# A change to a kernel

A Trainium2 kernel in raw Bass. Each change is traced through the code before it is run; then its result is given, and at the end why.

## The inputs

From the reference program:

~~~python
D_MODEL = 1024
BATCH = 1
SEQ = 512
DEPTH = 1
HEAD_DIM = 64
RWKV_HEADS = 16
RWKV_DIM = RWKV_HEADS * HEAD_DIM
DECAY_LORA = 64
AAA_LORA = 64
GATE_LORA = 160
GN_EPS = HEAD_DIM * 1e-5
RWKV_IN = 3 * RWKV_DIM + DECAY_LORA + AAA_LORA + GATE_LORA
DIL_GROUPS = ((128, 1), (512, 4), (2048, 16))
HEADS_PER_GROUP = 4
ATTN_HEADS = 3 * HEADS_PER_GROUP
ATTN_DIM = ATTN_HEADS * HEAD_DIM
ATTN_OUT_DIM = HEADS_PER_GROUP * HEAD_DIM
IN_SPLITS = (RWKV_DIM, RWKV_DIM, RWKV_DIM, DECAY_LORA, AAA_LORA, GATE_LORA,
             ATTN_DIM, ATTN_DIM, ATTN_DIM, D_MODEL, D_MODEL)
N_IN = RWKV_IN + 3 * ATTN_DIM + 2 * D_MODEL
MEM_LEN = 256
XATTN_HEADS = 4
XATTN_HEAD_DIM = D_MODEL // XATTN_HEADS
FFN_DIM = 4 * D_MODEL
NORM_EPS = 1e-6
DEPTH_2 = 2
F_WIDTH = D_MODEL
F_GROUP_DIM = 128
F_GROUPS = F_WIDTH // F_GROUP_DIM
RET_HEADS = 4
RET_DK = D_MODEL // RET_HEADS
RET_DV = D_MODEL // RET_HEADS
RET_QK = RET_HEADS * RET_DK
RET_V = RET_HEADS * RET_DV
CHUNK = 128
N_MOD = 6
def setup_inputs(seed=0):
    out = dict(first_inputs(seed))
    for name, value in second_inputs(seed + 1).items():
        if name != "x":
            out[name + "_2"] = value
    return out
def setup_inputs(seed=0):
    import zlib
    import numpy as np
    out = dict(_drawn_inputs(seed))
    spreads = {}
    factors = {'norm_mix_g': 3.945,
     'w2': 3.452,
     'a0': 4.133,
     'k_k': 5.35,
     'k_a': 3.173,
     'gn_w': 8.0,
     'gn_b': 8.0,
     'norm_x_g': 8.0,
     'norm_mem_g': 8.0,
     'norm_ffn_g': 3.089,
     'norm1_g_2': 7.319,
     'norm2_g_2': 6.045,
     'conv_b_2': 6.457,
     'final_g_2': 2.843}
    for name, (base, spread) in spreads.items():
        noise = np.random.default_rng([zlib.crc32(name.encode()), seed]).standard_normal(out[name].shape)
        drawn = base * np.exp(spread * noise) if base else spread * noise
        out[name] = __import__('jax').numpy.asarray(drawn.astype(out[name].dtype))
    for name, factor in factors.items():
        out[name] = (out[name] * factor).astype(out[name].dtype)
    return out
~~~

## The kernel

This version passes the check below. Parts that the changes do not touch are left out, as marked.

~~~python
from contextlib import ExitStack
import numpy as np
import concourse.bass as bass
from concourse import mybir
P = 128
F32 = mybir.dt.float32
F32R = mybir.dt.float32r
ALU = mybir.AluOpType
ACT = mybir.ActivationFunctionType
AX_X = mybir.AxisListType.X
D = 1024
S = 512
M = 256
KT = D // P
TC = S // P
CH = 64
NC = S // CH
PAIRS = 8
# ... lines 19 to 27 left out
ARENA = 20128
UNIT = 1024
# ... lines 30 to 55 left out
class Plan:
# ... lines 57 to 61 left out
    def plain(self, name, weight, layer, col, n, row=0, k=KT, src="A1"):
        start, per = len(self.tiles), UNIT // P
# ... lines 64 to 84 left out
        for which, j in order:
# ... lines 86 to 91 left out
    def token_major(self, name, weight, layer, col, cols, token_tiles, src="A1"):
        start = len(self.tiles)
        for c0 in range(0, cols, 512):
            w = min(512, cols - c0)
            per = UNIT // w
            us = [self.unit("rows", weight, layer, per * P * q, col + c0, w, per) for q in range(KT // per)]
            for t in range(token_tiles):
                self.tiles.append(dict(blocks=[(us[i // per], w * (i % per), i) for i in range(KT)], src=src,
                                       rows=True, width=w, token=t, col=c0))
# ... lines 101 to 103 left out
            self.tiles[t]["bank"] = BANKS - 1
    def place(self):
        on, uses, nxt = {}, [0] * BANKS, 0
# ... lines 107 to 113 left out
    def split(self, name, buf, n, free_after, but=0):
# ... lines 115 to 137 left out
        p.tiles[t]["bank"] = j % (BANKS - 1)
# ... lines 139 to 151 left out
        p.tiles[t]["bank"] = 2 + j % 2
    p.split_halves("n_ffn", "A1", "x_q")
    before = "x_out"
# ... lines 155 to 158 left out
        before = f"down{c}"
# ... lines 160 to 174 left out
        before = f"ret_out{l}"
# ... lines 176 to 184 left out
def build_program(nc, plan, ap, out):
# ... lines 186 to 200 left out
    with ctx:
# ... lines 202 to 204 left out
        def sem(name):
            if name not in sems:
                sems[name] = ctx.enter_context(nc.semaphore(name))
            return sems[name]
# ... lines 209 to 211 left out
        with nc.sbuf_tensor("arena2", [P, 2 * KT * S], F32) as arena2:
            pass
        acts = {"A2": sb("act2", [P, 2, KT, S], F32R), "A1": sb("act1", [P, 2, KT, S], F32R)}
        with nc.sbuf_tensor("relu", [P, 2, S], F32) as RELU:
            pass
        acts["YA"] = sb("act_attn", [P, 2, 2, S], F32R)
# ... lines 218 to 220 left out
        with nc.sbuf_tensor("squares_r", [P, TC, 256], F32R) as squares_r:
# ... lines 222 to 227 left out
        with nc.sbuf_tensor("arena_r", [P, ARENA], F32R) as arena_r:
            pass
        arena = sb("arena", [P, ARENA])
        psum = ctx.enter_context(nc.psum_tensor("bank", [P, 8, 512], F32))
        banks = [psum[:, i, :] for i in range(8)]
        free_at = [0]
        def take(*shape):
            n = 1
            for x in shape:
                n *= x
            a = arena[:, free_at[0]:free_at[0] + n]
            free_at[0] += n
            assert free_at[0] <= ARENA, (free_at[0], ARENA)
            if len(shape) == 2:
                return a.rearrange("p (a b) -> p a b", b=shape[1])
            if len(shape) == 3:
                return a.rearrange("p (a b c) -> p a b c", b=shape[1], c=shape[2])
            return a
# ... lines 246 to 249 left out
        ident, ones, heads, centring, strict, incl, ident_c, reset, quads = (
            tab(n) for n in ("ident", "ones", "heads", "centre", "strict", "incl", "ident_c", "reset", "quads"))
# ... lines 252 to 255 left out
        base = free_at[0]
        free_at[0] = 0
        RAW = take(2, 520)
        LORA = take(S)
        GD = take(2, S)
        LW_DA, LW_G = take(P), take(2, P)
        R, K, V = (take(S) for _ in range(3))
        ATT_AT = free_at[0]
        SW, W, WI, WX, A_, KK, YC, BO0 = (take(S) for _ in range(8))
        DIFF, RK, CS = square_sum[:], squares[:, 0, :], squares[:, 1, :]
        AR0 = take(NC, 2, CH)
        GATES_AT = free_at[0]
        HC = NC // 2
        free_at[0] += 4 * S
        TRI, LAB, LAK = (take(HC, 2, CH) for _ in range(3))
        PX, TRIT = (take(NC, CH) for _ in range(2))
        AZ = take(NC, 2, CH)
# ... lines 273 to 278 stand in the diff
        MCX = take(NC, P)
        BK, KK_, NP_, SC_ = (take(NC, CH) for _ in range(4))
        free_at[0] = 5 * KT * S // 4 + 3 * S
        YT, YSQ, BO1 = (take(S) for _ in range(3))
# ... lines 283 to 288 stand in the diff
        PT = take(2 * 1280)
# ... lines 290 to 292 left out
        free_at[0] = GATES_AT
        GATES = take(KT, S)
        YB = take(KT, S)
        MEM = take(KT, M)
        free_at[0] = base
# ... lines 298 to 303 left out
        assert free_at[0] <= GATES_AT + KT * S
        free_at[0] = base
# ... lines 306 to 308 left out
        free_at[0] = base
# ... lines 310 to 321 left out
        assert free_at[0] <= base + 4 * UNIT + ADA * P
        free_at[0] = base
        COS = reset
        SIN = take(S)
        RET_AT = free_at[0]
# ... lines 327 to 330 left out
        RQ_LO, RK_LO = (arena_r[:, RET_AT + 2 * S * i:RET_AT + 2 * S * (i + 1)].rearrange("p (a s) -> p a s", s=S)
                        for i in range(2))
        RV_LO = arena_r[:, RET_AT + 4 * S:RET_AT + 6 * S].rearrange("p (a b) -> p a b", b=256)
        RP_LO = arena_r[:, RET_AT + 6 * S:RET_AT + 10 * S].rearrange("p (a s) -> p a s", s=S)
# ... lines 335 to 339 left out
        RQ_HI, RK_HI = acts["YA"][:, 0], acts["YA"][:, 1]
        RV_HI = squares_r[:, :, :]
        RP_HI = acts["A2"][:, :, KT - 2:KT, :]
        free_at[0] = base
        FRAW = take(2, 528)
        CONV = take(2, 2, S)
        y_scratch = nc.dram_tensor("y_scratch", (PAIRS - 1, P, S), F32).ap()
# ... lines 347 to 360 left out
        def bank_of(t):
            return tiles[t]["bank"]
# ... lines 363 to 365 left out
            for t in tiles[stages[stage][1] - 1]["on"].values():
# ... lines 367 to 370 left out
        NOW = list(range(stages["qk1"][0], stages["v1"][1])), list(range(stages["lora"][0], stages["rkv0"][1]))
# ... lines 372 to 406 left out
        for p in range(PAIRS):
            for name, e in STEPS:
                if name != "zz" or p + 1 < PAIRS:
# ... lines 410 to 424 left out
            return x.rearrange("p (d r) s -> p r d s", r=2)
# ... lines 426 to 436 stand in the diff
            SIDE_AT[key] = n
# ... lines 438 to 440 left out
        def side_made(eng, name, p):
            eng.wait_ge(sem("side_made"), sum(1 for n, _ in SIDE[:SIDE_AT[name, p] + 1] if n != "kb"))
        def rsqrt(n):
            return stats[:, n % 2, :]
        def beside(p):
            if p + 2 < PAIRS:
                return list(range(*stages[f"rkv{p + 2}"]))
            t = stages["gate_a"][0] + 4 * (p + 2 - PAIRS)
            return list(range(t, t + 4))
        NORMS = ["mix", "mem", "x", "ffn", "final", "n2_0", "n1_1", "n2_1", "out"]
# ... lines 451 to 462 left out
        def half_cols(h):
            return slice(W2 * h, W2 * (h + 1))
# ... lines 465 to 473 left out
        for p in range(PAIRS):
            last = stages[f"rkv{p + 1}"][1] - 1 if p + 1 < PAIRS else stages["gate_a"][0] + 3
            REQUESTS += [(last, 2 * TC)] * (p > 0) + [(last, 2 * TC, 3)] * (p + 1 < PAIRS)
# ... lines 477 to 488 left out
        def _(sp):
            first_up = min(u for u, _, _ in tiles[stages["up0"][0]]["blocks"])
            for u in range(n_units):
# ... lines 492 to 500 left out
                if u == 3:
                    sp.dma_start(table[:, 256:TTOTAL], ap["table"][:, 256:TTOTAL]).then_inc(sem("ld_masks"), 16)
# ... lines 503 to 513 left out
        def _(pool):
            done = [0]
            def low_weights(end):
                for u in range(done[0], min(end, n_units)):
# ... lines 518 to 523 left out
                    for c in range(0, UNIT, UNIT // 4):
                        cols = slice(c, c + UNIT // 4)
                        ins = nc.gpsimd.tensor_tensor(w_lo[:, k, cols], w_raw[:, u % RAWS, cols], w_hi[:, k, cols].bitcast(F32),
# ... lines 527 to 545 left out
        def _(pe):
            seen = {"low": 0, "weights": 0}
            def tile(t, first_conv, n=S, only=None, half=None, norm=None, scaled=True):
                T = tiles[t]
# ... lines 550 to 557 left out
                for i, (u, col, k) in enumerate(T["blocks"]):
# ... lines 559 to 572 left out
                    first, last = i == 0, i == len(T["blocks"]) - 1
# ... lines 574 to 595 left out
            def sum_last(name, n=S):
# ... lines 597 to 600 left out
                for c in range(n // P):
                    cols = slice(c * P, (c + 1) * P)
# ... lines 603 to 605 left out
                for c in range(n // P):
                    cols = slice(c * P, (c + 1) * P)
# ... lines 608 to 637 left out
            def spread_half(norm, h):
                if norm == "final":
                    pe.wait_ge(sem("both_inverses"), h + 1)
                spread(banks[7 if h else 4], W2, first=TC // 2 if norm == "final" else 0)
            def closing(name, split, norm, first=0, behind=lambda t: None):
                t0, t1 = stages[name]
                for t in range(t0 + first, t1 - TAIL):
# ... lines 645 to 665 left out
                        if h == 0 and k == 5:
                            spread_half(norm, 1)
# ... lines 668 to 683 stand in the diff
                                              rsqrt(r)[:, at:at + 1].to_broadcast([P, w]), ident,
                                              start=True, stop=True)
# ... lines 686 to 702 left out
            def gated_stage(name, one, other, done=0):
                for t in range(stages[name][0] + done, stages[name][1]):
# ... lines 705 to 729 left out
            def scores(it):
# ... lines 731 to 739 left out
                for g in range(3):
                    tl = 6 * m + g
                    k0 = max(0, c - 1) * P if g == 0 else 0
                    for e, rows in enumerate((slice(0, 64), slice(64, P))):
                        mm = nc.tensor.matmul(banks[4 * (1 - e) + g][:, 0:(c + 1) * P - k0], QK[rows, tl, c * P:(c + 1) * P],
                                              QK[rows, 3 + tl, k0:(c + 1) * P], start=True, stop=True)
# ... lines 746 to 749 left out
            def turn(it):
                pe.wait_ge(sem("att_p"), it + 1)
                pe.wait_ge(sem("att_scored"), min(it + 2, 2 * TC))
                for b, at, w in turned_banks(it):
                    for n in range(at, at + w, P):
                        e, k = divmod(n, att_width(it))
                        mm = nc.tensor.transpose(banks[b][:, n - at:n - at + P], SCS[it % 2][:, e, k:k + P], ident)
# ... lines 757 to 792 left out
            pe.wait_ge(sem("ld_masks"), 16)
# ... lines 794 to 815 left out
            def turned(name, p, src):
                o = start_group(name, p)
                for d in range(NC // 2):
                    mm = nc.tensor.transpose(o[:, 0, P * d:P * (d + 1)], src[:, P * d:P * (d + 1)], ident)
                mm.then_inc(sem("rw_made"), 1)
            def turned_a(p):
                o = start_group("tA", p)
                for c in range(NC):
                    for rows in HALVES:
                        mm = nc.tensor.matmul(o[rows, 0, CH * c:CH * (c + 1)], ARs[p % 2][rows, c, 0, :], ident_c[rows],
                                              start=True, stop=True)
                mm.then_inc(sem("rw_made"), 1)
            def centred_values(p):
                o = start_group("tV", p)
                for d in range(NC // 2):
                    cols = slice(P * d, P * (d + 1))
                    mm = nc.tensor.matmul(o[:, 0, cols], V[:, cols], centring, start=True, stop=True)
                mm.then_inc(sem("rw_made"), 1)
            def next_rates(p):
                o = start_group("zz", p)
                pe.wait_ge(sem("lw_landed"), 16 * (p + 2))
                for h, rows in enumerate(HALVES):
                    mm = nc.tensor.matmul(o[:, h, :], LW_DA[rows, :], LORA[rows, :], start=True, stop=True)
                mm.then_inc(sem("rw_made"), 1)
            def values_inside(o, p):
                for d in range(NC // 2):
                    for h in range(2):
                        for rows in HALVES:
                            nc.tensor.matmul(o[rows, h, CH * d:CH * (d + 1)], RBB[rows, d, 2 * h, :], TAZ[rows, d, h, CH:P],
                                             start=d == 0, stop=False, skip_group_check=True)
                        for r, rows in enumerate(HALVES):
                            mm = nc.tensor.matmul(o[rows, h, CH * d:CH * (d + 1)], MRK[rows, d, h, :], VT_[rows, d, h, :],
                                                  start=False, stop=2 * d + r == 0, skip_group_check=True)
                mm.then_inc(sem("rw_inside"), 1)
            def values_of_states(o, p):
                for d in range(NC // 2):
                    for h, from_rows in enumerate(HALVES):
                        for r, rows in enumerate(HALVES):
                            c = 2 * d + r
                            if c:
                                mm = nc.tensor.matmul(o[rows, h, CH * d:CH * (d + 1)], ARs[p % 2][from_rows, c, 1, :],
# ... lines 857 to 862 left out
            def side(name, p):
                if (name, p) not in SIDE_AT:
                    return
                b = banks[7]
                side_free(pe, name, p)
                head_of_row = heads[:, 0:P:CH]
                if name == "zw":
                    pe.wait_ge(sem("lw_landed"), 16 * (p + 1))
                    mm = nc.tensor.matmul(b[:], LW_DA[0:64, :], LORA[0:64, :], start=True, stop=True)
# ... lines 872 to 880 stand in the diff
                        for r, rows in enumerate(HALVES):
                            mm = nc.tensor.matmul(b[rows, 2 * c:2 * c + 2], RK[:, P * c + CH * r:P * c + CH * (r + 1)],
                                                  head_of_row, start=True, stop=True)
                elif name == "kb":
# ... lines 885 to 892 stand in the diff
                    for d in range(NC // 2):
                        mm = nc.tensor.transpose(b[:, P * d:P * (d + 1)], YT[:, P * d:P * (d + 1)], ident)
                mm.then_inc(sem("side_made"), 1)
# ... lines 896 to 899 left out
            side("zw", 0)
            next_blocks(1, range(0, 2))
            side("za", 0)
            next_blocks(1, range(2, KT))
            side("ks", 0)
# ... lines 905 to 911 stand in the diff
                while piece[0] < min(end, KT * len(filler)):
                    tile(filler[piece[0] // KT], n_mix, only=piece[0] % KT)
                    piece[0] += 1
            for p in range(PAIRS):
# ... lines 916 to 919 left out
                more = p + 1 < PAIRS
                def ahead_side(name):
                    if more:
                        side(name, p + 1)
                    else:
                        pieces(1)
                def of(x, a=None, b=None):
                    return lambda rows, d, h: x[rows, d, h, a:b]
                def left(rows, c):
                    return TRIT[rows, c, :]
# ... lines 930 to 933 left out
                def raised(l):
                    emptied(pe, f"P{l}", p)
                    emptied(pe, f"X{l - 1}", p)
                    to_tokens(f"D{l}", p, left, lambda rows, c: PX[rows, c, :])
# ... lines 938 to 945 left out
                to_tokens("aB", p, lambda rows, c: AR[rows, c, 0, :], lambda rows, c: BK[rows, c, :])
                pe.wait_ge(sem("rw_ar"), p + 1)
                to_tokens("bM", p, lambda rows, c: BK[rows, c, :], lambda rows, c: AR[rows, c, :, :], P)
# ... lines 949 to 954 stand in the diff
                below(1)
                pe.wait_ge(sem("rw_kx"), p + 1)
                to_tokens("kM", p, lambda rows, c: KK_[rows, c, :], lambda rows, c: AR[rows, c, :, :], P)
# ... lines 958 to 965 left out
                if more:
# ... lines 967 to 973 left out
                side("ty", p - 1)
# ... lines 975 to 995 left out
                ahead_side("ks")
# ... lines 997 to 999 left out
                side("zg", p - 1)
# ... lines 1001 to 1003 left out
                to_tokens("TAX", p, left, lambda rows, c: AZ[rows, c, :, :], P)
                ahead_side("kb")
# ... lines 1006 to 1009 left out
                to_heads("N", p, (lambda rows, d, h: RBB[rows, d, 2 * h + 1, :], of(TAZ, CH, P)), (of(KT_), of(VT_)))
                emptied(pe, "tB", p)
# ... lines 1012 to 1018 stand in the diff
                pieces(1)
# ... lines 1020 to 1036 left out
            emptied(pe, "Y", PAIRS - 1)
            for i in range(3):
                tile(t0 + i, splits["y_attn"][0])
            side("ty", PAIRS - 1)
            tile(t0 + 3, splits["y_attn"][0])
            tile(t0 + 4, splits["y_attn"][0])
            side("zg", PAIRS - 1)
# ... lines 1044 to 1047 left out
            for i, t in enumerate(range(*stages["mix_out"])):
                for k in range(KT):
                    if i == 4 and k == 4:
                        sum_last("mem", M)
# ... lines 1052 to 1268 left out
        def _(act):
            ahead = [0]
            counts = {}
            def done(ins, signal, wait=False):
                counts[signal] = counts.get(signal, 0) + 1
                ins.then_inc(sem(signal), 1)
                if wait:
                    act.wait_ge(sem(signal), counts[signal])
            def follow(t):
                T = tiles[t]
                again = T["rows"] and tiles[t + 1]["blocks"][0][0] == T["blocks"][0][0]
# ... lines 1280 to 1283 left out
            def cast_to(last):
                while ahead[0] <= last:
# ... lines 1286 to 1289 left out
                    nc.scalar.copy(w_hi[:, k, :], w_raw[:, u % RAWS, :]).then_inc(sem("w_high"), 1)
                    ahead[0] += 1
            def take_tile(t, dst, n=S, func=ACT.Copy, scale=1.0, b0=0):
                if t not in NOW[0] and t not in NOW[1] and not tiles[t]["rows"]:
# ... lines 1294 to 1384 left out
            def take_operand(t):
                half = int(t >= stages["qk1"][0])
                j, T = t - stages[f"qk{half}"][0], tiles[t]
                if T["rows"]:
# ... lines 1389 to 1394 left out
            act.dma_start(LW_G, ap["lora_w"][0, :, 1:3, :]).then_inc(sem("lw_g_landed"), 16)
# ... lines 1396 to 1399 left out
            def take_slot(it, part):
                for t in slot_tiles(it, part):
                    first = KT * (NOW[0] + NOW[1]).index(t)
                    if t < stages["lora"][0]:
                        if tiles[t]["rows"]:
                            cast_to(units_until(first + 5))
                        take_operand(t)
                    else:
                        to_raw(t, t - stages["lora"][0])
                    cast_to(units_until(first + KT - 1))
# ... lines 1410 to 1412 left out
            def turned_out(it):
# ... lines 1414 to 1416 left out
                for b, at, w in turned_banks(it):
                    ins = nc.scalar.copy(PT[:, at:at + w], banks[b][:, 0:w])
                done(ins, "att_turned")
            for it in range(2 * TC):
# ... lines 1421 to 1427 left out
                done(ins, "att_exp")
# ... lines 1429 to 1434 left out
            done(nc.scalar.activation(LORA[0:64, :], LORA[0:64, :], ACT.Tanh), "lora_ready")
            turned_out(2 * TC - 1)
            for i in range(2):
                done(nc.scalar.activation(GD[:, i, :], GD[:, i, :], ACT.Sigmoid), "lora_ready")
# ... lines 1439 to 1444 left out
            def key_squares(p):
                act.wait_ge(sem("rw_kk"), p + 1)
                done(nc.scalar.activation(RK, KK, ACT.Square), "rw_kk_sq")
            def decays(p, i):
# ... lines 1449 to 1454 stand in the diff
            key_squares(0)
            follow(stages["rkv1"][0] + 1)
            for i in range(3):
                decays(0, i)
# ... lines 1459 to 1464 stand in the diff
                    if p:
                        made(act, "zz", p - 1)
                    else:
                        side_made(act, "za", 0)
# ... lines 1469 to 1485 left out
                gates = [] if p + 2 < PAIRS else list(enumerate(nxt, 4 * (p + 2 - PAIRS)))
# ... lines 1487 to 1490 left out
                turned("tV", VT_)
# ... lines 1492 to 1497 stand in the diff
                follow(nxt[0])
# ... lines 1499 to 1501 left out
                if more:
                    decays(p + 1, 0)
                copied("Z", by_head(AZ[:, :, 1, :]), in_columns("Z", p, CH))
                if more:
                    decays(p + 1, 1)
                solved(4)
                if more:
                    key_squares(p + 1)
                copied("tA", AZ[:, :, 0, :], one_bank("tA").rearrange("p (c s) -> p c s", s=CH))
                if more:
# ... lines 1512 to 1518 left out
                if p:
                    act.wait_ge(sem("y_out"), p)
                    act.dma_start(y_scratch[p - 1], YO[:, (p - 1) % 2, :]).then_inc(sem(f"y_stored{(p - 1) % 2}"), 16)
                    act.dma_start(LW_G, ap["lora_w"][p, :, 1:3, :]).then_inc(sem("lw_g_landed"), 16)
                if gates:
# ... lines 1524 to 1529 stand in the diff
                copied("Y", by_token(YT.rearrange("p (d h s) -> p d h s", h=2, s=CH)), in_columns("Y", p, CH))
                if gates:
                    gate(2)
                    gate(3)
# ... lines 1534 to 1539 stand in the diff
            act.dma_start(MEM, ap["mem"]).then_inc(sem("ld_mem"), 16)
            for t in range(*stages["attn_out"]):
                follow(t)
            q = splits["y_rwkv"][0]
            for j, t in enumerate(range(*stages["gate_r"])):
                evacuated(act, stages["attn_out"][0] + j)
                take_tile(t, GATES[:, j, :], func=ACT.Sigmoid)
                high(q + j)
            act.dma_start(H, ap["x"]).then_inc(sem("ld_x"), 16)
            def gates(t_gates):
                for t in t_gates:
                    i = counts.get("gate_ready", 0)
                    if i >= 2:
# ... lines 1553 to 1565 left out
            act.wait_ge(sem("ld_mem"), 16)
            q = splits["n_mem"][0]
            for i, t in enumerate(range(*stages["mix_out"])):
                follow(t)
                for j in range(2 * (i % 4), 2 * (i % 4) + 2):
                    if i < 4:
                        square("mem", j, MEM[:, j, :], M)
# ... lines 1573 to 1580 left out
            def take_memory(t):
                T = tiles[t]
# ... lines 1583 to 1601 left out
            for hd in range(XH):
                for c in range(TC):
                    act.wait_ge(sem("x_max"), TC * hd + c - c % 2 + 2)
                    done(nc.scalar.activation(XP[:, c, :], banks[4 + c // 2][:, M * (c % 2):M * (c % 2 + 1)], ACT.Exp,
# ... lines 1606 to 1613 left out
                for m in range(2):
                    ins = nc.scalar.copy(XPT[:, m, :], banks[m][:])
                done(ins, "x_turned")
# ... lines 1617 to 1644 left out
            for l in range(LAYERS):
                act.dma_start(DFT, ap["dft"]).then_inc(sem("fourier_tables"), 16)
                high_halves(f"n1_{l}", f"n1_{l}" if l else "final", f"fourier_in{l}", shifts_of(l, 0))
                if l == 0:
                    act.wait_ge(sem("residual_spread"), 1)
                    nc.scalar.copy(square_sum[:], banks[6][:]).then_inc(sem("residual_copied"), 1)
# ... lines 1651 to 1676 left out
                done(nc.scalar.copy(NYQUIST[0:KT, 0:HALF_WAVES], banks[4][0:KT, 0:HALF_WAVES]), "f_last_rows", wait=True)
# ... lines 1678 to 1686 left out
                def take_values(hd):
# ... lines 1688 to 1690 left out
                    for t in range(t0, t0 + TC):
# ... lines 1692 to 1695 left out
                        done(nc.scalar.activation(RV[:, c, :], src, ACT.Copy, scale=-1.0 / 256,
                                                  accum_out=ret_shift[:, c:c + 1]), "ret_meant", wait=True)
# ... lines 1698 to 1778 left out
        def _(dve):
            counts = {}
            V_ = nc.vector
            def do(ins, signal="vector_step", value=None):
                if value is None:
                    value = counts[signal] = counts.get(signal, 0) + 1
                ins.then_inc(sem(signal), 1)
                dve.wait_ge(sem(signal), value)
# ... lines 1787 to 1863 left out
            def add_half(name, j, h, scale):
# ... lines 1865 to 1870 left out
                ins = (V_.tensor_tensor(x, x, y, ALU.add) if scale is None else
# ... lines 1872 to 1936 left out
                do(V_.scalar_tensor_tensor(acts["A2"][:, 1, j, :], H[:, j, :], prm("g_mix", j),
                                           acts["A2"][:, 0, j, :].bitcast(F32), ALU.mult, ALU.subtract), "x_low")
# ... lines 1939 to 1958 left out
            do(V_.tensor_scalar(half_bias, prm("w0", 0, 16), 0.5, None, ALU.mult), "rw_zeroed")
# ... lines 1960 to 1965 left out
                do(V_.scalar_tensor_tensor(dst, DIFF, prm("mu", mu), RAW[:, i % 2, 8:8 + S], ALU.mult, ALU.add), "shift_done")
# ... lines 1967 to 1984 left out
            dve.wait_ge(sem("ld_masks"), 16)
# ... lines 1986 to 2024 left out
            def mask(m):
                return m.unsqueeze(1).unsqueeze(1).to_broadcast([P, 2, 4, CH])
# ... lines 2027 to 2030 left out
            def decay_sums(p):
                if not p:
                    dve.wait_ge(sem("side_emptied"), SIDE_AT["zw", 0] + 1)
# ... lines 2034 to 2038 left out
            def sums_before(p):
                do(V_.tensor_tensor(WX, CS, SW, ALU.subtract), "rw_cs")
            def key_statistic(p):
                side_made(dve, "ks", p)
# ... lines 2043 to 2045 left out
                do(V_.tensor_scalar(rsqrt(r), banks[7][:, 0:8], 1e-24, None, ALU.max), "stats_ready")
                side_emptied(V_.memset(spare, 0.0), "ks", p)
            def half_rates(p):
                if not p:
                    dve.wait_ge(sem("side_emptied"), SIDE_AT["za", 0] + 1)
# ... lines 2051 to 2057 left out
            def receptances(p):
                do(V_.scalar_tensor_tensor(RK, R, prm("r_k", p), K, ALU.mult, ALU.mult), "rw_rk")
            def unit_keys(p):
                spread_out()
                side_emptied(V_.tensor_tensor(KK, KK, banks[7][:], ALU.mult), "kb", p)
# ... lines 2063 to 2074 left out
                dve.wait_ge(sem("rw_w"), 3 * p + 2)
                do(V_.tensor_tensor(KK_, by_chunk(K), by_chunk(WI), ALU.mult), "rw_kx")
# ... lines 2077 to 2082 stand in the diff
            def square_sums(p):
                dve.wait_ge(sem("rw_ysq"), p + 1)
# ... lines 2085 to 2087 left out
            def normalise(p):
# ... lines 2089 to 2092 left out
                do(V_.tensor_tensor(y, y, rsqrt(r - 1).unsqueeze(2).to_broadcast([P, 8, CH]), ALU.mult), "spread", r)
            def scale_back(p, dst=YC):
                side_made(dve, "ty", p)
                side_emptied(V_.scalar_tensor_tensor(dst, banks[7][:], prm("gn_w", p), BOs[p % 2], ALU.mult, ALU.add),
                             "ty", p)
            def finish(p, src=YC):
                if p >= 2:
                    dve.wait_ge(sem(f"y_stored{p % 2}"), 16 * (p // 2))
                side_made(dve, "zg", p)
                side_emptied(V_.scalar_tensor_tensor(YO[:, p % 2, :], src, prm("gn_b", p), banks[7][:], ALU.add, ALU.mult),
                             "zg", p)
                do(V_.memset(spare, 0.0), "y_out" if p + 1 < PAIRS else "tmp_ready")
# ... lines 2105 to 2108 left out
            low(q_attn + 1)
            key_statistic(0)
# ... lines 2111 to 2117 stand in the diff
            decayed_b(0)
# ... lines 2119 to 2125 stand in the diff
                def strictly(name, dst):
                    made(dve, name, p)
# ... lines 2128 to 2144 left out
                def scanned(c):
# ... lines 2146 to 2148 left out
                    else:
                        dve.wait_ge(sem("rw_stepped"), p * (NC - 3) + c)
# ... lines 2151 to 2156 stand in the diff
                do(V_.tensor_tensor(triangle, in_columns("aB", p, CH), mask(level[:, 0, :]), ALU.mult))
                do(V_.tensor_tensor(triangle, triangle, mask(ident_c), ALU.add), "rw_emptied_v")
# ... lines 2159 to 2165 left out
                raised(1)
                if more:
# ... lines 2168 to 2179 stand in the diff
                if p:
                    scale_back(p - 1)
                raised(3)
                if more:
                    running_sums(p + 1)
                below(4)
                if more:
# ... lines 2187 to 2189 left out
                if more:
# ... lines 2191 to 2193 left out
                if more:
                    pair_difference(p + 1, 2)
                raised(5)
                if more:
# ... lines 2198 to 2200 left out
                    rated_keys(p + 1)
                if p:
# ... lines 2203 to 2209 stand in the diff
                do(V_.tensor_tensor(by_head(NP_), in_columns("N", p, CH),
                                    w_end.rearrange("p (d r) -> p r d", r=2).unsqueeze(3).to_broadcast([P, 2, 4, CH]),
# ... lines 2212 to 2219 left out
                if more:
# ... lines 2221 to 2223 left out
                scanned(5)
                if more:
# ... lines 2226 to 2232 stand in the diff
            t_attn = stages["attn_out"][0]
            def attention_out(j0, j1):
                for j in range(j0, j1):
                    evacuated(dve, stages["gate_a"][0] + j)
                    take_tile(t_attn + j, lambda b: V_.tensor_tensor(MERGED[:, j, :], GATES[:, j, :], b[:], ALU.mult))
# ... lines 2238 to 2243 stand in the diff
            dve.wait_ge(sem("ld_y"), 16)
            for j in range(PAIRS):
                if j < PAIRS - 1:
                    do(V_.tensor_copy(tmp[:, (q + j) % 2, :], YB[:, j, :]), "tmp_ready")
                else:
                    finish(PAIRS - 1, YSQ)
                if j:
                    low(q + j - 1)
            low(q + PAIRS - 1)
# ... lines 2253 to 2255 left out
            def gated_pairs(name, first, j0=0, j1=KT):
                for j in range(j0, j1):
                    g = gate()
                    evacuated(dve, plan.gates[name][0][j])
                    dst = MERGED[:, j, :] if first else g
                    take_tile(plan.gates[name][1][j], lambda b: V_.tensor_tensor(dst, g, b[:], ALU.mult))
                    if first:
# ... lines 2263 to 2275 left out
            for i in range(KT):
                if i == 4:
                    inverse_deviation("mem", M)
                for j in (range(2 * (i - 4), 2 * (i - 4) + 2) if i >= 4 else ()):
                    q = splits["n_mem"][0] + j
                    scaled_by(tmp[:, q % 2, 0:M], MEM[:, j, :], prm("g_mem", j), "tmp_ready", M)
# ... lines 2282 to 2285 left out
                for j in (range(2 * i, 2 * i + 2) if i < 4 else ()):
                    add_squares("mem", j, M)
# ... lines 2288 to 2481 left out
def constant_arrays():
    f = np.float32
    i = np.arange(P)
# ... lines 2485 to 2487 left out
    tables["ident"] = np.eye(P)
    tables["ones"] = np.ones((P, P))
    tables["heads"] = same
    tables["centre"] = np.eye(P) - same / CH
    s = np.arange(CH)
# ... lines 2493 to 2499 left out
    tables["level"] = np.concatenate(levels, 1)
    tables["ident_c"] = pos[:, None] == s[None, :]
    tables["reset"] = np.broadcast_to(np.arange(S) % CH != 0, (P, S))
    tables["quads"] = i[:, None] // ADA_ROWS == np.arange(ADA_GROUPS)[None, :]
    table = np.concatenate([np.asarray(tables[n], f) for n, _ in TABLE], 1)
    far = 1e30
    steps = i[:, None] + P - np.arange(2 * P)[None, :]
    dist = [np.where((steps >= 0) & (steps <= P), steps, far)]
    steps = i[:, None] + 3 * P - np.arange(4 * P)[None, :]
    for dilation in (4, 16):
        dist.append(np.where((steps >= 0) & (steps % dilation == 0), steps, far))
    dist = np.concatenate(dist, 1).astype(f)
# ... lines 2512 to 2514 left out
    quarter, half = np.arange(CH), np.arange(P)
    dft = [sequence_waves(i, 4 * np.arange(CH + 1))[0], sequence_waves(i, 4 * quarter[1:])[1]]
# ... lines 2517 to 2522 left out
    angle = (inv_freq[:, None] * np.arange(S, dtype=f)[None, :]).astype(f).astype(np.float64)
    rotary = np.stack([np.cos(angle), np.sin(angle)], 1).astype(f)
    strips = []
    d = np.arange(896)[None, :] - 384 - i[:, None]
# ... lines 2527 to 2529 left out
    return dict(table=table, dist=dist, dft=np.concatenate(dft, 1).astype(f), rotary=rotary,
# ... lines 2531 to 2533 left out
def pad_to(a, n):
    out = np.zeros(a.shape[:-1] + (n,), a.dtype)
    out[..., :a.shape[-1]] = a
    return out
def lay_out(inputs, plan):
# ... lines 2539 to 2545 stand in the diff
    q, v = np.concatenate(group), np.concatenate(group) + 1536
    order = np.concatenate([q[0:384], q[0:384] + 768, q[384:], q[384:] + 768, v])
    names["w_in_attn"] = w_in[:, :, 3360 + order]
    first = np.concatenate([P * g + np.arange(CH) for g in range(KT)])
    second = np.concatenate([P * g + np.append(CH, P - np.arange(1, CH)) for g in range(KT)])
    names["w_fourier_2"] = x["w_fourier_2"][:, np.concatenate([first, second]), :]
    f = np.float32
    weights = np.zeros((len(plan.source), P, UNIT), f)
    for u, src in enumerate(plan.source):
# ... lines 2555 to 2560 left out
        elif src[0] == "rows":
            _, name, layer, row, col, w, per = src
            m = names[name][layer]
            for b in range(per):
# ... lines 2565 to 2568 left out
    w2, a2, g2 = x["w2"][0], x["a2"][0], x["g2"][0]
    lora = np.zeros((PAIRS, P, 4, P), f)
# ... lines 2571 to 2578 stand in the diff
    for l in range(LAYERS):
        vec[f"norm1_{l}"], vec[f"norm2_{l}"] = x["norm1_g_2"][l], x["norm2_g_2"][l]
        vec[f"ada_b{l}"], vec[f"conv_b{l}"] = x["ada_b_2"][l], x["conv_b_2"][l]
        for i in range(3):
            vec[f"conv{i}_{l}"] = x["conv_w_2"][l, i]
    params = np.concatenate([vec[n].reshape(-1, P).T for n, _ in PARAMS], 1)
    arrays = dict(weights=weights, ada=ada, lora_w=lora, params=params, x=feature_major(x["x"][0]),
                  mem=feature_major(x["mem"][0]))
# ... lines 2587 to 2601 left out
~~~

## The check

Each version is built for the chip and then run in the instruction-level simulator with its race detector on. The run must end, and the outputs must be finite and agree with the reference within bounds. A version can fail by a data race, a semaphore race, a deadlock, NaN or inf, wrong values, a read of memory that it has not written, or a refusal by the build. The simulator fills memory that was never written with NaN and refuses most reads of bytes that still belong to an earlier tile. The race detector takes semaphore waits and drains, with what follows from them, as order. Queue order serves between TensorE's matmuls and transposes, except in the row-tile case below; on another engine it does not order a compute instruction's write after an earlier compute instruction's read, whatever the distance. It also counts as data races, when nothing orders them, two engines on one PSUM bank and 32-partition quadrant, reads included; two matmuls from different row tiles of one tiling mode into one bank and quadrant; and two Pool instructions in which different Q7 cores both read or both write the same 16 partitions, the cores being counted from each operand's start partition. A wait on an engine's compute instruction covers its earlier compute instructions. Most reads of SBUF or PSUM bytes last written under another tensor's name are refused, padding included.

## Change 1, to the kernel above

~~~diff
--- before.py
+++ after.py
@@ -273,6 +273,9 @@
         KT_, VT_, MRK = (take(HC, 2, CH) for _ in range(3))
         RBB = take(HC, 2 * 2, CH)
         TAZ = take(HC, 2, P)
+        rounded = arena_r[:, free_at[0]:free_at[0] + 4 * P].rearrange("p (a b) -> p a b", b=P)
+        LW_G_HI, LW_G_LO, HEADS_R = rounded[:, 0:2, :], rounded[:, 2, :], rounded[:, 3, :]
+        take(4 * P)
         main_arena = arena
         arena, free_at[0] = arena2, 0
         AR1 = take(NC, 2, CH)
@@ -283,6 +286,8 @@
         arena = main_arena
         ARs, BOs = (AR0, AR1), (BO0, BO1)
         YO = tmp
+        RKH, RKL, GD_LO, GD_HI = (acts["A2"][:, 1, 0, :], acts["A2"][:, 1, 1, :], acts["A2"][:, 1, 2, :],
+                                  acts["A2"][:, 1, 3:5, :])
         free_at[0] = ATT_AT
         QK = take(12, S)
         VT = take(TC, 768)
@@ -426,11 +431,10 @@
         HALVES = slice(0, CH), slice(CH, P)
         def by_chunk(a):
             return a.rearrange("p (c t) -> p c t", t=CH)
-        SIDE = [(n, 0) for n in ("zw", "za", "ks", "kb", "bo")]
+        SIDE = [(n, 0) for n in ("zw", "za", "ks", "kb")]
         for p in range(PAIRS + 1):
-            for n in ("ty", "ks", "zg", "kb", "bo"):
-                q = p - 1 if n in ("ty", "zg") else p + 1
-                if 0 <= q < PAIRS and (p, q) != (PAIRS, PAIRS):
+            for n, q in (("bo", p), ("ty", p - 1), ("ks", p + 1), ("zg", p - 1), ("kb", p + 1)):
+                if 0 <= q < PAIRS:
                     SIDE.append((n, q))
         SIDE_AT = {}
         for n, key in enumerate(SIDE):
@@ -668,16 +672,18 @@
             def spread_residual():
                 r = requests[0] - 2
                 for c in range(TC):
-                    mm = nc.tensor.matmul(banks[6][:, c * P:(c + 1) * P],
-                                          rsqrt(r + c // 2)[:, c % 2:c % 2 + 1].to_broadcast([P, P]), ident,
-                                          start=True, stop=True)
+                    mm = nc.tensor.transpose(banks[6][:, c * P:(c + 1) * P],
+                                             rsqrt(r + c // 2)[:, c % 2:c % 2 + 1].to_broadcast([P, P]), ident)
                 mm.then_inc(sem("residual_spread"), 1)
             def spread(bank, n=S, per=1, first=0):
                 requests[0] += 1
                 r = requests[0] - 1
                 pe.wait_ge(sem("inverse_ready"), r + 1)
                 for c in range(n // P):
-                    for i in range(per):
+                    if per == 1:
+                        mm = nc.tensor.transpose(bank[:, c * P:(c + 1) * P],
+                                                 rsqrt(r)[:, first + c:first + c + 1].to_broadcast([P, P]), ident)
+                    for i in range(per if per > 1 else 0):
                         w = P // per
                         at = first + per * c + i
                         mm = nc.tensor.matmul(bank[w * i:w * (i + 1), c * P:(c + 1) * P],
@@ -872,9 +878,11 @@
                 elif name == "za":
                     mm = nc.tensor.matmul(b[:], LW_DA[64:128, :], LORA[64:128, :], start=True, stop=True)
                 elif name == "zg":
-                    pe.wait_ge(sem("lw_g_landed"), 16 * (p + 1))
-                    nc.tensor.matmul(b[:], LW_G[:, 0, :], GD[:, 0, :], start=True, stop=False)
-                    mm = nc.tensor.matmul(b[:], LW_G[:, 1, :], GD[:, 1, :], start=False, stop=True)
+                    pe.wait_ge(sem("gate_weights_low"), p + 1)
+                    nc.tensor.matmul(b[:], LW_G_HI[:, 0, :], GD_HI[:, 0, :], start=True, stop=False)
+                    nc.tensor.matmul(b[:], LW_G_HI[:, 0, :], GD_LO, start=False, stop=False)
+                    nc.tensor.matmul(b[:], LW_G_LO, GD_HI[:, 0, :], start=False, stop=False)
+                    mm = nc.tensor.matmul(b[:], LW_G_HI[:, 1, :], GD_HI[:, 1, :], start=False, stop=True)
                 elif name == "ks":
                     pe.wait_ge(sem("rw_kk_sq"), p + 1)
                     for c in range(TC):
@@ -885,8 +893,9 @@
                     spread(b, per=2)
                     return
                 elif name == "bo":
-                    pe.wait_ge(sem("rw_rk"), p + 1)
-                    mm = nc.tensor.matmul(b[:], heads, RK, start=True, stop=True)
+                    pe.wait_ge(sem("rk_low"), p + 1)
+                    nc.tensor.matmul(b[:], HEADS_R, RKH, start=True, stop=False)
+                    mm = nc.tensor.matmul(b[:], HEADS_R, RKL, start=False, stop=True)
                 else:
                     requests[0] += 1
                     pe.wait_ge(sem("spread"), requests[0])
@@ -905,7 +914,6 @@
             next_blocks(2, range(0, 5))
             side("kb", 0)
             next_blocks(2, range(5, KT))
-            side("bo", 0)
             filler = [t for p in range(PAIRS) for t in beside(p)]
             piece = [0]
             def pieces_until(end):
@@ -949,6 +957,7 @@
                 pieces(2)
                 emptied(pe, "aB", p)
                 solved(0)
+                side("bo", p)
                 pieces(1)
                 emptied(pe, "aB", p)
                 emptied(pe, "bM", p)
@@ -1012,7 +1021,6 @@
                 emptied(pe, "TAX", p)
                 to_heads("RM", p, (of(TAZ, 0, CH), lambda rows, d, h: RBB[rows, d, 2 * h:2 * h + 2, :]), w=P)
                 pieces(2)
-                ahead_side("bo")
                 b = start_group("scan", p)
                 pe.wait_ge(sem("rw_mcx"), p + 1)
                 scan_step(b, 1)
@@ -1449,6 +1457,12 @@
                 act.wait_ge(sem("rw_cs"), p + 1)
                 dst, src, sign = ((W, CS, 1), (WI, CS, -1), (WX, WX, 1))[i]
                 done(nc.scalar.activation(dst, src, ACT.Exp, scale=sign * LOG_DECAY), "rw_w")
+            def high_products(p):
+                act.wait_ge(sem("rw_rk"), p + 1)
+                done(nc.scalar.copy(RKH, RK), "rk_high")
+            def high_gate_weights(p):
+                act.wait_ge(sem("lw_g_landed"), 16 * (p + 1))
+                done(nc.scalar.copy(LW_G_HI, LW_G), "lw_g_high")
             half_tanh("zw", 0, SW, 0)
             half_tanh("za", 0, A_, 8)
             high(q_attn + 1)
@@ -1459,6 +1473,9 @@
             raw(1, 0)
             raw(1, 1)
             follow(stages["rkv1"][0] + 2)
+            act.wait_ge(sem("ld_masks"), 16)
+            done(nc.scalar.copy(HEADS_R, heads), "heads_rounded", wait=True)
+            high_products(0)
             for p in range(PAIRS):
                 more = p + 1 < PAIRS
                 if more:
@@ -1492,6 +1509,10 @@
                 solved(1)
                 if more:
                     next_rates()
+                if p:
+                    high_gate_weights(p - 1)
+                else:
+                    done(nc.scalar.copy(GD_HI, GD), "gate_inputs_high")
                 if more:
                     raw(p + 1, 2)
                 solved(2)
@@ -1524,6 +1545,8 @@
                     follow(nxt[3])
                     gate(0)
                     gate(1)
+                if more:
+                    high_products(p + 1)
                 made(act, "Y", p)
                 done(nc.scalar.activation(by_token(YSQ.rearrange("p (d h s) -> p d h s", h=2, s=CH)), in_columns("Y", p, CH),
                                           ACT.Square), "rw_ysq")
@@ -1534,6 +1557,7 @@
                 if not gates:
                     raw(p + 2, 1)
                 follow(nxt[2])
+            high_gate_weights(PAIRS - 1)
             act.wait_ge(sem("y_stored0"), 16 * PAIRS // 2)
             act.wait_ge(sem("y_stored1"), 16 * (PAIRS // 2 - 1))
             act.dma_start(YB[:, 0:PAIRS - 1, :], y_scratch.rearrange("j p t -> p j t")).then_inc(sem("ld_y"), 16)
@@ -2077,6 +2101,20 @@
             def chunk_ends(p):
                 dve.wait_ge(sem("rw_w"), 3 * p + 1)
                 do(V_.tensor_copy(w_ends[:, p % 2, :], by_chunk(W)[:, :, CH - 1]))
+            def low_products(p):
+                dve.wait_ge(sem("rk_high"), p + 1)
+                do(V_.tensor_tensor(RKL, RK, RKH.bitcast(F32), ALU.subtract), "rk_low")
+            def low_gate_inputs():
+                dve.wait_ge(sem("gate_inputs_high"), 1)
+                do(V_.tensor_tensor(GD_LO, GD[:, 0, :], GD_HI[:, 0, :].bitcast(F32), ALU.subtract))
+                rows = slice(32, 64)
+                do(V_.tensor_tensor(GD_HI[rows, 1, :], GD[rows, 1, :], GD_HI[rows, 1, :].bitcast(F32), ALU.subtract))
+            def low_gate_weights(p):
+                dve.wait_ge(sem("lw_g_high"), p + 1)
+                do(V_.tensor_tensor(LW_G_LO, LW_G[:, 0, :], LW_G_HI[:, 0, :].bitcast(F32), ALU.subtract))
+                rows = slice(64, 96)
+                do(V_.tensor_tensor(LW_G_HI[rows, 1, :], LW_G[rows, 1, :], LW_G_HI[rows, 1, :].bitcast(F32), ALU.subtract),
+                   "gate_weights_low")
             def bonus(p):
                 side_made(dve, "bo", p)
                 side_emptied(V_.tensor_tensor(BOs[p % 2], banks[7][:], V, ALU.mult), "bo", p)
@@ -2111,7 +2149,6 @@
             half_rates(0)
             scaled_rates(0)
             rated_keys(0)
-            receptances(0)
             unit_keys(0)
             rated_unit_keys(0)
             decayed_a(0)
@@ -2119,7 +2156,7 @@
             decayed_r(0)
             decayed_k(0)
             chunk_ends(0)
-            bonus(0)
+            receptances(0)
             for p in range(PAIRS):
                 AR = ARs[p % 2]
                 more = p + 1 < PAIRS
@@ -2151,6 +2188,7 @@
                     do(V_.scalar_tensor_tensor(SC_[:, c + 1, :], slot_of("scan", p)[:, 0, CH * c:CH * (c + 1)],
                                                w_end[:, c:c + 1], NP_[:, c, :], ALU.mult, ALU.add),
                        "rw_emptied_v" if last else "rw_state")
+                low_products(p)
                 if more:
                     pair_difference(p + 1, 0)
                 made(dve, "aB", p)
@@ -2168,12 +2206,16 @@
                     pair_mixed(p + 1, 0)
                 if p:
                     norm_statistic(p - 1)
+                bonus(p)
                 below(2)
                 raised(2)
                 if more:
                     decay_sums(p + 1)
                 if p:
                     normalise(p - 1)
+                    low_gate_weights(p - 1)
+                else:
+                    low_gate_inputs()
                 below(3)
                 if more:
                     half_rates(p + 1)
@@ -2203,7 +2245,6 @@
                     finish(p - 1)
                 if more:
                     decayed_r(p + 1)
-                    receptances(p + 1)
                     unit_keys(p + 1)
                     rated_unit_keys(p + 1)
                 made(dve, "N", p)
@@ -2226,7 +2267,7 @@
                     decayed_a(p + 1)
                 scanned(6)
                 if more:
-                    bonus(p + 1)
+                    receptances(p + 1)
                     decayed_b(p + 1)
                     decayed_k(p + 1)
             q = splits["y_rwkv"][0]
@@ -2238,6 +2279,7 @@
             square_sums(PAIRS - 1)
             norm_statistic(PAIRS - 1)
             normalise(PAIRS - 1)
+            low_gate_weights(PAIRS - 1)
             attention_out(0, 3)
             scale_back(PAIRS - 1, YSQ)
             attention_out(3, KT)
@@ -2539,7 +2581,8 @@
     x = {k: np.asarray(v) for k, v in inputs.items()}
     w_in = x["w_in"]
     names = dict(x)
-    names["w_in_lora"] = pad_to(w_in[:, :, 3072:3360], 384)
+    thrice = np.concatenate([np.arange(3360), np.arange(3328, 3360), np.arange(3328, 3360)])
+    names["w_in_lora"] = pad_to(w_in[:, :, thrice[3072:]], 384)
     order = np.concatenate([np.arange(P) + 1024 * s + P * p for p in range(PAIRS) for s in range(3)])
     names["w_in_pair"] = w_in[:, :, order]
     group = [np.arange(P) + P * (2 * g + half) for half in range(2) for g in range(3)]
@@ -2571,8 +2614,8 @@
     for p in range(PAIRS):
         c = slice(P * p, P * (p + 1))
         lora[p, 0:64, 0], lora[p, 64:128, 0] = w2[:, c], a2[:, c]
-        lora[p, :, 1], lora[p, 0:32, 2] = g2[0:128, c], g2[128:160, c]
-    vec = {"g_mix": x["norm_mix_g"], "mu": pad_to(x["shift_mu"], 27 * P), "w0": x["w0"], "a0": x["a0"],
+        lora[p, :, 1], lora[p, 0:96, 2] = g2[0:128, c], np.tile(g2[128:160, c], (3, 1))
+    vec = {"g_mix": x["norm_mix_g"], "mu": pad_to(x["shift_mu"][:, thrice], 27 * P), "w0": x["w0"], "a0": x["a0"],
            "k_k": x["k_k"], "k_a": x["k_a"], "r_k": x["r_k"], "gn_w": x["gn_w"], "gn_b": x["gn_b"],
            "g_x": x["norm_x_g"], "g_mem": x["norm_mem_g"], "g_ffn": x["norm_ffn_g"], "g_final": x["norm_final_g"],
            "c": np.tile(x["c_2"].reshape(ADA_CHUNKS, ADA_ROWS), (1, ADA_GROUPS)), "g_out": x["final_g_2"]}
~~~

### Trace

1. Hunks in order.
   - 273: `rounded` in `arena_r` after `TAZ`, 4*P words: `LW_G_HI`, `LW_G_LO`, `HEADS_R`.
   - 283: `RKH`, `RKL`, `GD_LO`, `GD_HI` in `acts["A2"][:, 1, 0:5]`.
   - 426: `SIDE` order; "bo" of pair p now sits in iteration p.
   - 668: transposes replace matmuls in `spread_residual` and in `spread` with per 1.
   - 872, 885: "zg" and "bo" on rounded operands; waits `gate_weights_low`, `rk_low`.
   - 905, 949, 1012: the "bo" call moves to after `solved(0)`.
   - 1449 to 1534: ACT copies `high_products`, `high_gate_weights`, `HEADS_R`, `GD_HI`.
   - 2077 to 2238: DVE low halves; `bonus` and `receptances` move.
   - 2539, 2571: host arrays, gate rows 128..159 held three times.

2. Space in the main arena, in words, from `free_at[0] = 0`. `RAW` ends at 1040, `LORA` 1552, `GD` 2576, `LW_DA` 2704, `LW_G` 2960, `R, K, V` 4496. Eight S takes end at 8592 and `AR0` at 9616, which is `GATES_AT`. The skip of 4*S gives 11664, `TRI, LAB, LAK` 13200, `PX, TRIT` 14224, `AZ` 15248, `KT_, VT_, MRK` 16784, `RBB` 17808, `TAZ` 18832. The new block is 18832..19344, below `ARENA` 20128. In bytes 77376 against 80512. The build has space.

3. Does the A2 placement hit `arena2`? `AR1` is 0..1024, `MCX` 1024..2048, `BK` to `SC_` 2048..4096. `YT` starts at 5*4096//4 + 1536 = 6656. `acts["A2"][:, 1, 0]` is at 4096, so the five new slices fill 4096..6656 exactly. They touch no RWKV buffer, and they are written and read under the act2 name. Whether an earlier reader of the mix low half in A2 is finished depends on left-out tile sources. `AR1` and `YT` already occupy the same memory, as parts of `arena2`, at this phase.

4. Does the SIDE order match the call order? For p = 0 the list gives bo0, ks1, kb1; PE calls bo(0), ks(1), kb(1). For p = 3: bo3, ty2, ks4, zg2, kb4; PE calls bo after `solved(0)`, then `side("ty", p - 1)`, ks, zg, kb. For p = 7: bo7, ty6, zg6. At PAIRS: ty7, zg7, called after the loop. The bo entry for q = 8 fails the range test. The order agrees.

5. Do the bo waits form a cycle? DVE issues `receptances(p)` at the end of iteration p-1, ACT `high_products(p)` in that iteration after the place of `gate(0)` and `gate(1)`, before `made(act, "Y", p - 1)`. DVE `low_products(p)` opens iteration p and waits `rk_high` p+1. PE "bo" then waits `rk_low` p+1, and `bonus(p)` comes after `norm_statistic(p - 1)`. `receptances(1)` needs `R`, `K` of pair 1, already available to the `decayed_r` above it. No cycle shows. `RK` is rewritten by `key_squares(p + 1)`, which waits `rw_kk` raised by DVE later than `low_products(p)`.

6. Are the gate products right? `GD_HI` rows 32..63 of the second slab are replaced by the residual of the same input, and `LW_G_HI` rows 64..95 by the weight residual. Products over rows 0..95 are hi*hi, hi*lo of the input and lo of the weight*hi. Rows 96..127 have zero weights from `np.zeros`. The first 128 rows use the three separate matmuls. The DVE inputs share quadrants 1 and 2 respectively. The split is consistent.

7. Transposes on `rsqrt` broadcasts: for an input whose 128 columns are equal, `in.T @ ident` gives the values that the matmul gave. The flag and size [P, P] agree with the old form.

8. Who else owns words 18832..19344? The later layout sets `free_at[0] = GATES_AT`, then `GATES = take(KT, S)` 9616..13712, `YB` 13712..17808, `MEM = take(KT, M)` 17808..19856. So `MEM` covers `TAZ` and the entire new block. Formerly, of the RWKV buffers, the `MEM` load only had to follow the readers of `TAZ`, whose work ends within "Y" of the last pair. The new block lives longer.

9. Is the `MEM` load ordered after the last use? ACT after the loop runs `high_gate_weights(PAIRS - 1)`, which is `done(nc.scalar.copy(LW_G_HI, LW_G), "lw_g_high")` with `wait=False`. It then waits `y_stored0` at 16*4 = 64 and `y_stored1` at 16*3 = 48, starts the `YB` load, and then `act.dma_start(MEM, ap["mem"])`. The stores counted are those of pairs 0..6: `y_scratch[p - 1]` is stored in iteration p, up to p = 7. Neither wait concerns pair 7's gate weights.

10. Who still uses the block then? DVE after the loop runs `square_sums`, `norm_statistic`, `normalise`, and only then `low_gate_weights(PAIRS - 1)`, which waits `lw_g_high` 8, reads `LW_G_HI`, writes `LW_G_LO` and rows 64..95 of `LW_G_HI`. PE `side("zg", PAIRS - 1)` waits `gate_weights_low` 8 and comes after five attention-output tiles and "ty". It reads 18832..19216. ACT waits for no `gate_weights_low`, no `side_made` of zg 7 and not its own eighth `lw_g_high` before starting `MEM`.

11. Could ACT queue position close it? The DMA runs on the SDMA engines, and the Trainium skill's DMA page gives the completion semaphore as the ordering an author has; a queue position does not make the DVE and PE accesses precede it. The `MEM` write is unordered against the ACT copy into `LW_G_HI`, against the DVE accesses and against the PE reads. The first pair, ACT write then DMA write, is unordered on any schedule. `follow(nxt[2])` stands before the copy, so it cannot supply the missing wait.

12. Weighing: the counts, SIDE order, A2 slots and arithmetic agree. The `MEM` load into words 17808..19856 over live `LW_G_HI` and `LW_G_LO` is unordered for the last pair, whatever the timing. A refused read under another name, or damaged gates, could follow in PE's zg(7), but the conflicting write comes earlier. The forecast is a data race in SBUF between the `MEM` DMA and the last pair's gate weights.

Verdict before the run: it fails with a data race (chance of passing: 5 in 100).

### Result

The version failed with a data race.

~~~text
RaceCondition: Single-core race (core 0)
WRITE(arena) without proper synchronization with prior op WRITE(arena_r) which is Activation instruction #388, but this WRITE is only synchronized with Activation instructions through #382. The current op is SDMA packets on HWDGE queue of Activation (qActDynamicHW) engines 0,1,2,3,4,5,6,7,8,9,10,11,12,13,14,15 (#31 on engine 0).
Prior Instruction I-24076 : ACT TensorCopy wait:S[lw_g_landed]>=128 out=[dt.float32r@arena_r_set+18832:[[20128, 128], [1, 256]]] in=[dt.float32@arena_set+2704:[[20128, 128], [1, 256]]]  update:S[lw_g_high]++1
Current Instruction I-24080 : ACT DMACopy out=[dt.float32@arena_set+17808:[[20128, 128], [1, 2048]]] in=[dt.float32@in_mem_set:[[2048, 128], [1, 2048]]] queue=qActDynamicHW mode=Copy oob_is_err=True cce_op=AluOpType.bypass single_packet=False ant_dge_precooked=True  update:S[ld_mem]+=16
~~~

## Trying a fix

Steps 8 to 11 found this: I-24080 writes `MEM` from word 17808 over `LW_G_HI` at 18832, ordered through Activation #382 only, not #388, copy I-24076. The load must follow zg(7). Waiting in place would withhold the attention-output `follow` calls, so it moves behind the gate loop.

~~~diff
--- before.py
+++ after.py
@@ -1562,5 +1562,4 @@
             act.wait_ge(sem("y_stored1"), 16 * (PAIRS // 2 - 1))
             act.dma_start(YB[:, 0:PAIRS - 1, :], y_scratch.rearrange("j p t -> p j t")).then_inc(sem("ld_y"), 16)
-            act.dma_start(MEM, ap["mem"]).then_inc(sem("ld_mem"), 16)
             for t in range(*stages["attn_out"]):
                 follow(t)
@@ -1570,4 +1569,5 @@
                 take_tile(t, GATES[:, j, :], func=ACT.Sigmoid)
                 high(q + j)
+            act.dma_start(MEM, ap["mem"]).then_inc(sem("ld_mem"), 16)
             act.dma_start(H, ap["x"]).then_inc(sem("ld_x"), 16)
             def gates(t_gates):
~~~

The gate loop waits for the last attention-output tiles, which PE issues after zg(7). PE's wait on `gate_weights_low` brings in the DVE accesses, and DVE's wait on `lw_g_high` brings in the ACT copy. No count or space changes, and the printed `ld_mem` wait stays later. The risks are a left-out earlier reader of `MEM` and a hidden fault in A2; both look small. Chance of passing: 84 in 100.

The patched version passed the check.

The run confirms that moving the load ends the race and builds without deadlock; the patched version was not run on a chip. That `tile(t0 + i, ...)` makes the attention-output tiles, and that the last ones follow zg(7) on PE, was guessed from partly left-out lines. The patch cures the fault and keeps the change. It gives up the load's overlap with the gate loop. The code shows no second place to mend.

## Why change 1 failed

The deciding rule is from the check: a queue position does not order a DMA after its issuing engine's earlier compute instructions; a wait or an explicit drain does. Before the change, `TAZ` was the last RWKV buffer under `MEM` and ACT's `made(act, "Y", p)` covered its readers, while `zg` read `LW_G`, outside `MEM`.

A chip is at risk too (not run): no wait held the load back from DVE's `low_gate_weights(PAIRS - 1)` and PE's `zg`, so gate weights or `MEM` could be overwritten.

The trace in hindsight. The forecast was right, and steps 8 to 11 decided it. Step 5 leans on left-out lines for when `rw_kk` is raised and for pair 1's operands, and step 3 left the earlier readers of A2 open. The patched version keeps those lines and passes, so both doubts close for this check. The unordered DVE and PE accesses of step 10 are the same fault, and since the race detector accepts the patched version, the moved load is ordered after them too.

To carry over. When a new buffer takes arena words that a later layout reuses, list every engine's last access to it and check that the later load's issuing queue waits for them, directly or through another engine's wait, and does not merely stand behind them.
